# Two transformer blocks with attention, recurrent and convolution mixers and MLPs

A Trainium2 kernel in Tile, and a series of changes to it. Each change is traced through the code, then its result is given.

Activations stay in SBUF as 16 slabs of 128 features by 256 positions, and each weight chunk is loaded by DMA, split into a `hi` and a `lo` part and multiplied on the TensorEngine by activations that are split the same way. `group` accumulates up to 16 such tiles in one of two `mm` PSUM banks, and `scaled`, `residual` or an activation copy empties the bank. The recurrent, convolution and attention branches are Python generators in `side.q`; `side.turn()` advances them between weight chunks while credit lasts, so their instructions are interleaved with the matmuls. Python lists such as `ready`, `there`, `cq_sc` and `v_ok` keep a generator from tracing a read before its producer has been traced. On the chip the tracked accesses of each tile order the engines, and a limited number of slots per tag (three for `big`, four for `lg`, two for `aux`) bounds what is in flight.

## The inputs

The reference program's inputs, by name, type and shape:

~~~text
x: float32 [1, 256, 2048]
norm_mix_g: float32 [1, 2048]
w_in: float32 [1, 2048, 12296]
lru_conv_w: float32 [1, 4, 512]
lru_conv_b: float32 [1, 512]
lru_wr: float32 [1, 8, 64, 64]
lru_br: float32 [1, 512]
lru_wi: float32 [1, 8, 64, 64]
lru_bi: float32 [1, 512]
lru_lambda: float32 [1, 512]
pool_w: float32 [1, 4, 128, 128]
pool_scale: float32 [1, 512]
sconv_w: float32 [1, 3, 512]
q_norm_g: float32 [1, 64]
k_norm_g: float32 [1, 64]
forget_b: float32 [1, 8]
w_branch: float32 [1, 4, 512, 2048]
w_out: float32 [1, 2048, 2048]
norm_mlp_g: float32 [1, 2048]
w_mlp_up: float32 [1, 2048, 8192]
w_mlp_down: float32 [1, 8192, 2048]
norm1_g_2: float32 [1, 2048]
w_in_2: float32 [1, 2048, 3840]
a_q_g_2: float32 [1, 64]
a_k_g_2: float32 [1, 64]
conv_w_2: float32 [1, 31, 512]
conv_b_2: float32 [1, 512]
conv_ln_g_2: float32 [1, 512]
conv_ln_b_2: float32 [1, 512]
c_q_g_2: float32 [1, 64]
c_k_g_2: float32 [1, 64]
c_sinks_2: float32 [1, 16]
w_out_2: float32 [1, 2048, 2048]
norm2_g_2: float32 [1, 2048]
w_gate_2: float32 [1, 2048, 5632]
w_up_2: float32 [1, 2048, 5632]
w_down_2: float32 [1, 5632, 2048]
~~~

## The kernel

This version passes the check below.

~~~python
from contextlib import ExitStack
import numpy as np
import concourse.bass as bass
import concourse.tile as tile
from concourse import mybir
from concourse._compat import with_exitstack
F32 = mybir.dt.float32
F32R = mybir.dt.float32r
I32 = mybir.dt.int32
AF = mybir.ActivationFunctionType
ALU = mybir.AluOpType
AX = mybir.AxisListType
D = 2048
S = 256
FF1 = 8192
FF2 = 5632
BIG = 1.0e30
AHEAD = 120
RATE1 = 1.6
RATE2 = 1.0
RATE3 = 1.9
EPS = 1e-6
WINDOWS = (2, 4, 8, 16)
PACK = [
    ("g_mix", 16), ("g_mlp", 16), ("g_n1", 16), ("g_n2", 16),
    ("lru_cw", 16), ("lru_cb", 4), ("lru_br", 4), ("lru_bi", 4), ("lru_lam", 4),
    ("pool_scale", 4), ("sconv_w", 12), ("forget_b", 1),
    ("q_g", 1), ("k_g", 1), ("aq_g", 1), ("ak_g", 1), ("cq_g", 1), ("ck_g", 1),
    ("conv_w", 124), ("conv_b", 4), ("ln_g", 4), ("ln_b", 4), ("sinks", 16),
]
CONST = [
    ("ident", 128), ("m0", 128), ("m1", 256), ("ma0", 128), ("ma1", 256), ("mc1", 256),
    ("strip", 32), ("onehot", 8), ("gm", 6), ("cnt", 64),
]
def _offsets(spec):
    out, o = {}, 0
    for n, w in spec:
        out[n] = (o, w)
        o += w
    return out, o
PACK_AT, PACK_W = _offsets(PACK)
CONST_AT, CONST_W = _offsets(CONST)
class Side:
    def __init__(self, rate):
        self.rate, self.credit, self.q = rate, 0.0, []
    def add(self, g):
        self.q.append(g)
        return g
    def step(self, g):
        c = next(g, None)
        if c is None:
            self.q.remove(g)
        return c
    def turn(self):
        self.credit = min(self.credit + self.rate, 2 * self.rate)
        for g in list(self.q):
            if self.credit <= 0:
                break
            self.credit -= self.step(g) or 0.0
    def finish(self, *gens):
        while any(g in self.q for g in gens or list(self.q)):
            for g in list(gens or self.q):
                if g in self.q:
                    self.step(g)
@with_exitstack
def two_blocks(ctx: ExitStack, tc: tile.TileContext, a: dict, out: bass.AP):
    nc = tc.nc
    act, dve, pe, pool = nc.scalar, nc.vector, nc.tensor, nc.gpsimd
    const = ctx.enter_context(tc.tile_pool(name="const", bufs=1))
    big = ctx.enter_context(tc.tile_pool(name="big", bufs=3))
    rawp = ctx.enter_context(tc.tile_pool(name="rawp", bufs=4))
    hip = ctx.enter_context(tc.tile_pool(name="hip", bufs=3))
    lop = ctx.enter_context(tc.tile_pool(name="lop", bufs=3))
    t1 = ctx.enter_context(tc.tile_pool(name="t1", bufs=4))
    tiny = ctx.enter_context(tc.tile_pool(name="tiny", bufs=4))
    mmp = ctx.enter_context(tc.tile_pool(name="mmp", bufs=2, space=bass.MemoryType.PSUM))
    auxp = ctx.enter_context(tc.tile_pool(name="auxp", bufs=2, space=bass.MemoryType.PSUM))
    res = const.tile([128, 16, S], F32, name="res")
    pack = const.tile([128, PACK_W], F32, name="pack")
    con = const.tile([128, CONST_W], F32, name="con")
    ones = const.tile([128, 128], F32, name="ones")
    rb = const.tile([128, S], F32, name="rb")
    sqacc = const.tile([128, S], F32, name="sqacc")
    rc = const.tile([128, 2, 1], F32, name="rc")
    r2 = const.tile([128, 2, 1], F32, name="r2")
    def P(name, i=0, n=None):
        o, w = PACK_AT[name]
        return pack[:, o + i:o + i + (n or 1)]
    def C(name, i=0, n=None):
        o, w = CONST_AT[name]
        return con[:, o + i:o + i + (w if n is None else n)]
    ident = C("ident")
    side = Side(RATE1)
    def aux(shape, name):
        return auxp.tile(shape, F32, tag="aux", name=name)
    def tmp(name="tm"):
        return t1.tile([128, S], F32, tag="tm", name=name)
    def th_tile(name="th"):
        return t1.tile([128, S], F32, tag="th", name=name, bufs=6)
    def load(src, shape, ahead=AHEAD):
        raw = rawp.tile(shape, F32, tag="raw", name="raw")
        hi = hip.tile(shape, F32R, tag="hi", name="hi")
        lo = lop.tile(shape, F32R, tag="lo", name="lo")
        with tc.high_priority(offset=ahead):
            nc.sync.dma_start(out=raw, in_=src)
            act.activation(hi, raw, AF.Copy)
            dve.tensor_sub(lo, raw, hi)
        return hi, lo
    def k_tile(ps, hi, lo, x, first, last, wide):
        if wide:
            if last:
                pe.matmul(ps[:, :S], lo, x[:, :S], start=False, stop=False)
            pe.matmul(ps, hi, x, start=first, stop=last)
            if not last:
                pe.matmul(ps[:, :S], lo, x[:, :S], start=False, stop=False)
        else:
            pe.matmul(ps[:, :S], hi, x[:, :S], start=first, stop=False)
            pe.matmul(ps[:, :S], hi, x[:, S:], start=False, stop=False)
            pe.matmul(ps[:, :S], lo, x[:, :S], start=False, stop=last)
    def group(w, xs, wide, k0=0, ks=None, ps=None, part=(True, True), pre=None, cut=8):
        ks = list(range(16)) if ks is None else ks
        if ps is None:
            ps = mmp.tile([128, 512], F32, tag="mm", name="ps")
        for h in range(0, len(ks), cut):
            kk = ks[h:h + cut]
            n = len(kk)
            hi, lo = pre[h // cut] if pre else load(w[:, k0 + kk[0]:k0 + kk[0] + n], [128, n, 128])
            for i, k in enumerate(kk):
                k_tile(ps, hi[:, i], lo[:, i], xs[:, k], part[0] and h + i == 0, part[1] and h + i == len(ks) - 1, wide)
            side.turn()
        return ps
    def scaled(ps, r, out_ap, wide):
        if wide:
            s = tmp("s")
            act.activation(s, ps[:, S:], AF.Copy)
            dve.tensor_add(s, ps[:, :S], s)
            dve.tensor_mul(out_ap, s, r)
        else:
            dve.tensor_mul(out_ap, ps[:, :S], r)
    def split(dst, k, src):
        act.activation(dst[:, k, :S], src, AF.Copy)
        dve.tensor_sub(dst[:, k, S:], src, dst[:, k, :S])
    def split_scaled(dst, k, src, g, on_act=True):
        if on_act:
            act.activation(dst[:, k, :S], src, AF.Identity, scale=g)
        else:
            dve.tensor_scalar(dst[:, k, :S], src, g, None, op0=ALU.mult)
        dve.scalar_tensor_tensor(dst[:, k, S:], src, g, dst[:, k, :S], op0=ALU.mult, op1=ALU.subtract)
    def rsqrt(v, tile_):
        sh = tile_(I32)
        dve.tensor_scalar(sh, v.bitcast(I32), 1, None, op0=ALU.logical_shift_right)
        y0 = tile_(I32)
        dve.tensor_scalar(y0, sh, -1, 0x5F3759DF, op0=ALU.mult, op1=ALU.add)
        y = y0.bitcast(F32)
        for i in range(3):
            u = tile_(F32)
            dve.tensor_mul(u, y, y)
            dve.scalar_tensor_tensor(u, u, -0.5, v, op0=ALU.mult, op1=ALU.mult)
            z = tile_(F32)
            dve.scalar_tensor_tensor(z, u, 1.5, y, op0=ALU.add, op1=ALU.mult)
            y = z
        return y
    def log1p_exp_neg_abs(z, tile_, got):
        m, e, q = tile_(F32), tile_(F32), tile_(F32)
        dve.scalar_tensor_tensor(m, z, -1.0, z, op0=ALU.mult, op1=ALU.max)
        act.activation(e, m, AF.Exp, scale=-1.0)
        yield 0.35
        dve.tensor_scalar(m, e, 2.0, None, op0=ALU.add)
        dve.reciprocal(m, m)
        yield 2.3
        dve.tensor_mul(e, e, m)
        dve.tensor_mul(q, e, e)
        dve.tensor_scalar(m, q, 1.0 / 19, None, op0=ALU.mult)
        yield 1.0
        for c in (17, 15, 13, 11, 9, 7, 5, 3):
            dve.scalar_tensor_tensor(m, m, 1.0 / c, q, op0=ALU.add, op1=ALU.mult)
            if c % 4 == 3:
                yield 0.7
        dve.scalar_tensor_tensor(m, m, 1.0, e, op0=ALU.add, op1=ALU.mult)
        dve.tensor_scalar(m, m, 2.0, None, op0=ALU.mult)
        got.append(m)
        yield 0.6
    def tiny_rsqrt(v, n):
        return rsqrt(v, lambda dt: tiny.tile([128, 2, n], dt, tag="crs", name="crs", bufs=8))
    def columns(ps, tiles, rhs):
        n = rhs.shape[-1]
        for i, t in enumerate(tiles):
            for h in range(2):
                pe.matmul(ps[:, h, n * i:n * i + n], t[:, 128 * h:128 * h + 128], rhs, start=True, stop=True)
    def inv_rms(sq, width):
        ps = aux([128, 2, 1], "cps")
        columns(ps, [sq], ones[:, 0:1])
        v = tiny.tile([128, 2, 1], F32, tag="cv", name="v")
        dve.tensor_scalar(v, ps, 1.0 / width, EPS, op0=ALU.mult, op1=ALU.add)
        return tiny_rsqrt(v, 1)
    def head_rms(ps, n):
        v = tiny.tile([128, 2, n], F32, tag="hv", name="hv")
        for h in range(2):
            dve.tensor_scalar(v[:, h], ps[:, h], r2[:, h], EPS, op0=ALU.mult, op1=ALU.add)
        y = tiny_rsqrt(v, n)
        o = tiny.tile([128, 2, n], F32, tag="ho", name="ho")
        for h in range(2):
            dve.tensor_scalar(o[:, h], y[:, h], rc[:, h], None, op0=ALU.mult)
        return o
    def spread(c, name):
        pb = aux([128, S], name)
        for h in range(2):
            pe.matmul(pb[:, 128 * h:128 * h + 128], c[:, h].to_broadcast([128, 128]), ident, start=True, stop=True)
        return pb
    def norm():
        y = inv_rms(sqacc, D)
        dve.tensor_copy(rc, y)
        act.activation(rb, spread(y, "pb"), AF.Copy)
        dve.tensor_mul(r2, y, y)
    def square_in(r, first):
        if first:
            act.activation(sqacc, r, AF.Square)
        else:
            q = tmp("q")
            act.activation(q, r, AF.Square)
            dve.tensor_add(sqacc, sqacc, q)
    def residual(j, ps, scale, wide, g, dst, first):
        r = res[:, j]
        dve.scalar_tensor_tensor(r, ps[:, :S], scale, r, op0=ALU.mult, op1=ALU.add)
        if wide:
            dve.scalar_tensor_tensor(r, ps[:, S:], scale, r, op0=ALU.mult, op1=ALU.add)
        if g is not None:
            split_scaled(dst, j, r, g)
            square_in(r, first)
    def head_rows(tiles, pool_, got, there=None):
        n = len(tiles)
        while there is not None and len(there) < n - 2:
            yield 0.0
        ps = aux([2 * n, S], "hps")
        for j, t in enumerate(tiles):
            while there is not None and len(there) <= j:
                yield 0.0
            sq = tmp("sq")
            act.activation(sq, t, AF.Square)
            pe.matmul(ps, C("strip", 16 - 2 * j, 2 * n), sq, start=j == 0, stop=j == n - 1)
            if j % 2:
                yield 0.1
        rows = pool_.tile([2 * n, S], F32, tag=f"hrow{n}", name="hrow")
        act.activation(rows, ps, AF.Copy)
        yield 0.1
        ct = aux([128, 2, 2 * n], "ct")
        for h in range(2):
            pe.transpose(ct[:, h], rows[:, 128 * h:128 * h + 128], ident[0:2 * n, 0:2 * n])
        y = head_rms(ct, 2 * n)
        yield 1.4
        rt = aux([2 * n, S], "rt")
        for h in range(2):
            pe.transpose(rt[:, 128 * h:128 * h + 128], y[:, h], ident)
        act.activation(rows, rt, AF.Copy)
        got.append(rows)
        yield 0.1
    def head_scale(rows, j, pool_):
        ps = aux([128, S], "hsc")
        n = rows.shape[0]
        es = pool_.tile([n, 2, 64], F32, tag="es", name="es", bufs=2)
        pool.tensor_copy(es, ident[0:n, 2 * j:2 * j + 2].unsqueeze(2).to_broadcast([n, 2, 64]))
        pe.matmul(ps, es, rows, start=True, stop=True)
        return ps
    def scale_qk(qt, kt, g, rows, nq, pool_):
        for j in range(nq):
            dve.tensor_mul(qt[j], qt[j], head_scale(rows, j, pool_))
            dve.scalar_tensor_tensor(kt[j], kt[j], g, head_scale(rows, nq + j, pool_), op0=ALU.mult, op1=ALU.mult)
            yield 0.7
    def attn_head(att, h, qt, kt, v, m0, m1, dst, kd, ready, pair, scale=None, init=None, cum=None, sinks=None, pts=None, v_ok=True):
        while not ready():
            yield 0.0
        sc = scale() if scale is not None else None
        cm = cum() if cum is not None else None
        lg = auxp.tile([128, 512], F32, tag="lg", name="lg", bufs=4)
        sl = slice(64 * h, 64 * h + 64)
        seg = (slice(0, 128), slice(128, 384))
        for b in (1, 0):
            n = 128 * b + 128
            pe.matmul(lg[:, seg[b]], qt[sl, 128 * b:128 * b + 128], kt[sl, 0:n], start=True, stop=cm is None)
            if cm is not None:
                pe.matmul(lg[:, seg[b]], cm[0][:, 128 * b:128 * b + 128], cm[1][:, 0:n], start=False, stop=True)
        yield 0.2 if cm is not None else 0.0
        sp = att.tile([128, 384], F32, tag="sp", name="sp", bufs=4)
        mn = tiny.tile([128, 2], F32, tag="mn", name="mn", bufs=6)
        sm = tiny.tile([128, 2], F32, tag="sm", name="sm", bufs=6)
        for b in (1, 0):
            dve.tensor_tensor_reduce(
                sp[:, seg[b]], lg[:, seg[b]], (m0, m1)[b], 1.0 if sc is None else sc[:, b],
                3.0e38 if init is None else init, op0=ALU.add, op1=ALU.min, accum_out=mn[:, b:b + 1])
            act.activation(sp[:, seg[b]], sp[:, seg[b]], AF.Exp, bias=mn[:, b:b + 1], scale=-1.0, accum_out=sm[:, b:b + 1])
        yield 0.85
        if sinks is not None:
            dd = tiny.tile([128, 2], F32, tag="dd", name="dd")
            act.activation(dd, mn, AF.Exp, bias=sinks)
            dve.tensor_add(sm, sm, dd)
        rs = tiny.tile([128, 2], F32, tag="rcp", name="rcp", bufs=6)
        dve.reciprocal(rs, sm)
        for b in range(2):
            dve.tensor_scalar(sp[:, seg[b]], sp[:, seg[b]], rs[:, b:b + 1], None, op0=ALU.mult)
        yield 0.5
        if not pair:
            pair.append(att.tile([128, 2, 384], F32, tag="pts", name="pts", bufs=1 if cum is not None else 2) if pts is None else pts)
        pt = pair[0]
        for i in range(3):
            pe.transpose(lg[:, 128 * i:128 * i + 128], sp[:, 128 * i:128 * i + 128], ident)
        act.activation(pt[:, h], lg[:, 0:384], AF.Copy)
        pair.append(h)
        yield 0.0
        if h:
            while not v_ok or len(pair) < 3:
                yield 0.0
            o = lg[:, 0:S]
            for c0, p0, kb, st, en in ((0, 0, 0, True, True), (128, 128, 0, True, False), (128, 256, 1, False, True)):
                for i in range(2):
                    pe.matmul(o[64 * i:64 * i + 64, c0:c0 + 128], v(i, kb), pt[:, i, p0:p0 + 128], start=st, stop=en)
            split(dst, kd, o)
            yield 0.4
    def moving(w, xs, n):
        ps = [mmp.tile([128, 512], F32, tag="mm", name=f"mv{h}") for h in range(2)]
        for i in range(8):
            hi, lo = load(w[i], [128, 2, n])
            for k in range(2):
                kk = 2 * i + k
                for h in range(2):
                    xh = xs[:, kk, 128 * h:128 * h + 128]
                    xl = xs[:, kk, S + 128 * h:S + 128 * h + 128]
                    pe.matmul(ps[h][:, :n], xh, hi[:, k], start=kk == 0, stop=False)
                    pe.matmul(ps[h][:, :n], xh, lo[:, k], start=False, stop=False)
                    pe.matmul(ps[h][:, :n], xl, hi[:, k], start=False, stop=kk == 15)
            side.turn()
        return ps
    act.dma_start(out=pack, in_=a["pack"])
    wf = []
    for i in range(8):
        nc.sync.dma_start(out=res[:, 2 * i:2 * i + 2], in_=a["xT"][:, 2 * i:2 * i + 2])
        if i % 2 == 0:
            wf.append(load(a["w_f"][0][:, 2 * i:2 * i + 4], [128, 4, 128], 0))
    pool.memset(ones, 1.0)
    xs = big.tile([128, 16, 512], F32R, tag="big", name="xs")
    for k in range(16):
        split_scaled(xs, k, res[:, k], P("g_mix", k), on_act=k % 2 == 1)
    ph = ExitStack()
    ph1 = ph.enter_context(tc.tile_pool(name="ph1", bufs=1))
    def p1(name, dt=F32):
        return ph1.tile([128, S], dt, tag=name, name=name)
    ab = big.tile([128, 18, S], F32, tag="big", name="ab")
    q_t = [ab[:, j] for j in range(4)]
    k_t = [ab[:, 4 + j] for j in range(4)]
    v_t = ab[:, 8:12].rearrange("p (h c) t -> p h (c t)", h=2)
    wri = ab[:, 12:16].rearrange("p a (b c) -> p (a b) c", b=2)
    wpl = ab[:, 16:18].rearrange("p a (b c) -> p (a b) c", b=2)
    ps_f = group(a["w_f"][0], xs, False, pre=wf, cut=4)
    for i in range(8):
        sq2 = ph1.tile([128, 2, S], F32, tag="thr", name="sq2", bufs=2)
        act.activation(sq2, res[:, 2 * i:2 * i + 2], AF.Square)
        if i == 0:
            dve.tensor_add(sqacc, sq2[:, 0], sq2[:, 1])
        else:
            dve.tensor_add(sqacc, sqacc, sq2[:, 0])
            dve.tensor_add(sqacc, sqacc, sq2[:, 1])
    nc.sync.dma_start(out=con, in_=a["con"])
    ps_q = group(a["w_in"][20], xs, False)
    norm()
    cums = []
    def forget_gen():
        z = p1("u")
        scaled(ps_f, rb, z, False)
        dve.tensor_scalar(z, z, P("forget_b"), None, op0=ALU.add)
        yield 0.6
        l1 = []
        yield from log1p_exp_neg_abs(z, lambda dt: ph1.tile([128, S], dt, tag="rs", name="lf", bufs=4), l1)
        dve.scalar_tensor_tensor(z, z, 0.0, l1[0], op0=ALU.min, op1=ALU.subtract)
        yield 0.35
        cum = p1("tt")
        dve.tensor_tensor_scan(cum, ones[:, 0:1].to_broadcast([128, S]), z, 0.0, op0=ALU.mult, op1=ALU.add)
        chi = p1("av", F32R)
        act.activation(chi, cum, AF.Copy)
        dve.tensor_sub(cum, cum, chi)
        yield 0.9
        cl, cr = p1("cl", F32R), p1("cr")
        dve.tensor_scalar(z, chi, C("gm", 0, 1), C("gm", 2, 1), op0=ALU.mult, op1=ALU.add)
        dve.scalar_tensor_tensor(cl, cum, C("gm", 1, 1), z, op0=ALU.mult, op1=ALU.add)
        dve.tensor_scalar(z, chi, C("gm", 3, 1), C("gm", 5, 1), op0=ALU.mult, op1=ALU.add)
        dve.scalar_tensor_tensor(cr, cum, C("gm", 4, 1), z, op0=ALU.mult, op1=ALU.add)
        cums.extend((cl, cr))
        yield 1.1
    gqk = tiny.tile([128, 1], F32, tag="gqk", name="gqk")
    dve.scalar_tensor_tensor(gqk, P("q_g"), -0.125, P("k_g"), op0=ALU.mult, op1=ALU.mult)
    ready, v_ok = [], []
    def qk_gen(pool_, there, ready):
        rows = []
        yield from head_rows(q_t + k_t, pool_, rows, there)
        for c in scale_qk(q_t, k_t, gqk, rows[0], 4, pool_):
            ready.append(1)
            yield c
    there = []
    side.add(forget_gen())
    side.add(qk_gen(ph1, there, ready))
    act.activation(q_t[0], ps_q[:, :S], AF.Copy)
    there.append(0)
    for j in range(1, 8):
        act.activation(q_t[j] if j < 4 else k_t[j - 4], group(a["w_in"][20 + j], xs, False)[:, :S], AF.Copy)
        there.append(j)
    ys = big.tile([128, 16, 512], F32R, tag="big", name="ys")
    def head1(j, h, pair):
        def cum():
            crh = ph1.tile([128, S], F32R, tag="crh", name="crh", bufs=4)
            dve.tensor_scalar(crh, cums[1], C("onehot", 2 * j + h, 1), None, op0=ALU.mult)
            return cums[0], crh
        return attn_head(ph1, h, q_t[j], k_t[j], lambda i, kb: v_t[:, kb, 128 * j + 64 * i:128 * j + 64 * i + 64],
                         C("m0"), C("m1"), ys, 12 + j, lambda: len(ready) > j and cums, pair, cum=cum, v_ok=v_ok)
    for j in range(4):
        pair = []
        for h in range(2):
            side.add(head1(j, h, pair))
    mv = moving(a["w_v"], xs, 512)
    for h in range(2):
        act.activation(v_t[:, h], mv[h], AF.Identity, scale=rc[:, h])
    v_ok.append(1)
    nc.sync.dma_start(out=wri, in_=a["lru_w"])
    nc.sync.dma_start(out=wpl, in_=a["pool_w"])
    sp4 = tiny.tile([128, 4], F32, tag="sp4", name="sp4")
    l4 = []
    for _ in log1p_exp_neg_abs(P("lru_lam", 0, 4), lambda dt: tiny.tile([128, 4], dt, tag="l4", name="l4"), l4):
        pass
    dve.tensor_scalar(sp4, P("lru_lam", 0, 4), -1.0, 0.0, op0=ALU.mult, op1=ALU.max)
    dve.tensor_add(sp4, sp4, l4[0])
    dve.tensor_scalar(sp4, sp4, 4.0, None, op0=ALU.mult)
    sp4n = tiny.tile([128, 4], F32, tag="sp4n", name="sp4n")
    dve.tensor_scalar(sp4n, sp4, -1.0, None, op0=ALU.mult)
    hbr = tiny.tile([128, 8], F32, tag="hbr", name="hbr")
    dve.tensor_scalar(hbr, P("lru_br", 0, 8), 0.5, None, op0=ALU.mult)
    def lru_gen(j, xa):
        u = p1("u")
        act.activation(u, xa[:, 0:S], AF.Identity, scale=P("lru_cw", j), bias=P("lru_cb", j))
        for k in range(1, 4):
            dve.scalar_tensor_tensor(u, xa[:, k:k + S], P("lru_cw", 4 * k + j), u, op0=ALU.mult, op1=ALU.add)
        yield 1.05
        pr = aux([128, 2, S], "pr")
        thr = ph1.tile([128, 2, S], F32, tag="thr", name="thr", bufs=2)
        for i in range(2):
            pe.matmul(pr[:, i], wri[:, 4 * i + j], u, start=True, stop=True)
            act.activation(thr[:, i], pr[:, i], AF.Tanh, scale=0.5, bias=hbr[:, 4 * i + j:4 * i + j + 1])
        tt = p1("tt")
        act.activation(tt, thr[:, 0], AF.Tanh, scale=sp4[:, j:j + 1], bias=sp4[:, j:j + 1])
        av = p1("av")
        act.activation(av, thr[:, 0], AF.Exp, scale=sp4n[:, j:j + 1], bias=sp4n[:, j:j + 1])
        yield 0.05
        dve.scalar_tensor_tensor(u, thr[:, 1], 1.0, u, op0=ALU.add, op1=ALU.mult)
        dve.scalar_tensor_tensor(u, u, 0.5 ** 0.5, tt, op0=ALU.mult, op1=ALU.mult)
        dve.scalar_tensor_tensor(tt, tt, 1.0, tt, op0=ALU.add, op1=ALU.mult)
        yield 1.05
        y = rsqrt(tt, lambda dt: ph1.tile([128, S], dt, tag="rs", name="rs", bufs=4))
        yield 3.4
        dve.tensor_mul(u, u, y)
        dve.tensor_tensor_scan(tt, av, u, 0.0, op0=ALU.mult, op1=ALU.add)
        split(ys, j, tt)
        yield 1.2
    def pool_gen(j, xp):
        win = WINDOWS[j]
        cur, sh = xp, 1
        while sh < win:
            nx = ph1.tile([128, S + 16], F32, tag="pad2", name="nx", bufs=2)
            if 2 * sh < win:
                pool.memset(nx[:, 0:16], 0.0)
            o = 16 if 2 * sh >= win else sh
            dve.tensor_add(nx[:, o:], cur[:, o:], cur[:, o - sh:S + 16 - sh])
            cur, sh = nx, 2 * sh
        yield 0.35 * (j + 1)
        pl = p1("u")
        dve.scalar_tensor_tensor(pl[:, 16:], cur[:, 32:], 1.0 / win, xp[:, 32:], op0=ALU.mult, op1=ALU.subtract)
        dve.tensor_mul(pl[:, :16], cur[:, 16:32], C("cnt", 16 * j, 16))
        dve.tensor_sub(pl[:, :16], pl[:, :16], xp[:, 16:32])
        yield 0.5
        pp = aux([128, S], "pp")
        pe.matmul(pp, wpl[:, j], pl, start=True, stop=True)
        split_scaled(ys, 4 + j, pp, P("pool_scale", j))
        yield 0.35
    def sconv_gen(j, zc, gb):
        cv = p1("u")
        act.activation(cv, zc[:, 0:S], AF.Identity, scale=P("sconv_w", j))
        for k in range(1, 3):
            dve.scalar_tensor_tensor(cv, zc[:, k:k + S], P("sconv_w", 4 * k + j), cv, op0=ALU.mult, op1=ALU.add)
        dve.tensor_mul(cv, cv, gb)
        yield 1.05
        split(ys, 8 + j, cv)
        yield 0.35
    seq = []
    def in_turn(n):
        for i in range(n):
            while len(seq) <= i:
                yield 0.0
            yield from seq[i]
    side.add(in_turn(12))
    for j in range(4):
        xa = ph1.tile([128, S + 3], F32, tag="pad", name="xa", bufs=3)
        pool.memset(xa[:, 0:3], 0.0)
        scaled(group(a["w_in"][j], xs, False), rb, xa[:, 3:], False)
        seq.append(lru_gen(j, xa))
    for j in range(4):
        zc = ph1.tile([128, S + 2], F32, tag="pad", name="zc", bufs=3)
        pool.memset(zc[:, 0:2], 0.0)
        gc = th_tile("gc")
        scaled(group(a["w_in"][12 + j], xs, False), rb, gc, False)
        xc = th_tile("xc")
        scaled(group(a["w_in"][16 + j], xs, False), rb, xc, False)
        dve.tensor_mul(zc[:, 2:], gc, xc)
        gb = th_tile("gb")
        scaled(group(a["w_in"][8 + j], xs, False), rb, gb, False)
        seq.append(sconv_gen(j, zc, gb))
    for j in range(4):
        xp = ph1.tile([128, S + 16], F32, tag="pad", name="xp", bufs=3)
        pool.memset(xp[:, 0:16], 0.0)
        scaled(group(a["w_in"][4 + j], xs, False), rb, xp[:, 16:], False)
        seq.append(pool_gen(j, xp))
    mg = None
    for j in range(16):
        ths = []
        for n in (3, 0, 2, 1):
            g = th_tile()
            scaled(group(a["w_g"][16 * n + j], xs, True), rb, g, True)
            act.activation(g, g, AF.Tanh, scale=0.5)
            ths.append(g)
        if j == 0:
            side.finish()
            ph.close()
            mg = big.tile([128, 16, 512], F32R, tag="big", name="mg")
        for hb in range(2):
            hi, lo = load(a["w_b"][j][:, 8 * hb:8 * hb + 8], [128, 8, 128])
            for i in range(2):
                n = (3, 0, 2, 1)[2 * hb + i]
                pb = auxp.tile([128, S], F32, tag="lg", name="pbr", bufs=4)
                for k in range(4):
                    k_tile(pb, hi[:, 4 * i + k], lo[:, 4 * i + k], ys[:, 4 * n + k], k == 0, k == 3, False)
                g = ths[2 * hb + i]
                dve.scalar_tensor_tensor(g, g, 1.0, pb, op0=ALU.add, op1=ALU.mult)
                if hb or i:
                    dve.tensor_add(ths[0], ths[0], g)
        split(mg, j, ths[0])
    xs = big.tile([128, 16, 512], F32R, tag="big", name="xs1")
    for j in range(16):
        residual(j, group(a["w_out"][j], mg, True), 0.5, True, P("g_mlp", j), xs, j == 0)
    norm()
    def up1(c):
        t = big.tile([128, 16, 512], F32R, tag="big", name="a1")
        for i in range(16):
            u = tmp("uu")
            scaled(group(a["w_up"][16 * c + i], xs, True), rb, u, True)
            dve.scalar_tensor_tensor(u, u, 0.0, u, op0=ALU.max, op1=ALU.mult)
            split(t, i, u)
        return t
    def down1(c, t):
        last = c == 3
        nx = big.tile([128, 16, 512], F32R, tag="big", name="xs2") if last else None
        for j in range(16):
            residual(j, group(a["w_down"][j], t, True, k0=16 * c), 1.0, True, P("g_n1", j) if last else None, nx, j == 0)
        return nx
    ts = {0: up1(0), 1: up1(1)}
    down1(0, ts[0])
    ts[2] = up1(2)
    down1(1, ts[1])
    ts[3] = up1(3)
    down1(2, ts[2])
    xs = down1(3, ts[3])
    norm()
    W2 = a["w_in2"]
    mix = big.tile([128, 16, 512], F32R, tag="big", name="mix")
    ph = ExitStack()
    ph2 = ph.enter_context(tc.tile_pool(name="ph2", bufs=1))
    cwh = ph2.tile([128, 124], F32, name="cwh")
    dve.tensor_scalar(cwh, P("conv_w", 0, 124), 0.5, None, op0=ALU.mult)
    lnh = ph2.tile([128, 8], F32, name="lnh")
    dve.tensor_scalar(lnh, P("ln_g", 0, 8), 0.5, None, op0=ALU.mult)
    onesw = ph2.tile([128, 128], F32, name="onesw")
    pool.memset(onesw, 1.0 / 512)
    nsk = ph2.tile([128, 16], F32, name="nsk")
    dve.tensor_scalar(nsk, P("sinks", 0, 16), -1.0, None, op0=ALU.mult)
    yb = ph2.tile([128, 4, S], F32, name="yb")
    ab = big.tile([128, 31, S], F32, tag="big", name="ab2")
    q_t = [ab[:, j] for j in range(4)]
    k_t = [ab[:, 4 + j] for j in range(4)]
    v_t = ab[:, 8:12].rearrange("p (h c) t -> p h (c t)", h=2)
    cq_t, ckp = ab[:, 12:20], ab[:, 20:22]
    ptx = ph2.tile([128, 3, S], F32, name="ptx")
    pt_t = [x.rearrange("p a t -> p (a t)").rearrange("p (h x) -> p h x", h=2)
            for x in (ab[:, 22:25], ab[:, 25:28], ab[:, 28:31], ptx)]
    side.rate = RATE2
    hps = []
    def conv_gen(j):
        while len(hps) <= j:
            yield 0.0
        hp = hps[j]
        y = yb[:, j]
        act.activation(y, hp[:, 0:S], AF.Identity, scale=cwh[:, j:j + 1], bias=P("conv_b", j))
        for k in range(1, 31):
            dve.scalar_tensor_tensor(y, hp[:, k:k + S], cwh[:, 4 * k + j:4 * k + j + 1], y, op0=ALU.mult, op1=ALU.add)
            if k % 2 == 0:
                yield 0.7
    def ln_gen():
        for j in range(4):
            yield from conv_gen(j)
        mu = aux([128, S], "mu")
        for j in range(4):
            pe.matmul(mu, onesw, yb[:, j], start=j == 0, stop=j == 3)
        yield 0.05
        va = ph2.tile([128, S], F32, name="va")
        for j in range(4):
            dve.tensor_sub(yb[:, j], yb[:, j], mu)
            if j == 0:
                act.activation(va, yb[:, j], AF.Square)
            else:
                q = tmp("vq")
                act.activation(q, yb[:, j], AF.Square)
                dve.tensor_add(va, va, q)
            yield 0.7
        lc = inv_rms(va, 512)
        yield 1.0
        lb = spread(lc, "lb")
        act.activation(va, lb, AF.Copy)
        yield 0.05
        for j in range(4):
            y = yb[:, j]
            dve.tensor_mul(y, y, va)
            act.activation(y, y, AF.Identity, scale=lnh[:, j:j + 1], bias=lnh[:, 4 + j:5 + j])
            th = ph2.tile([128, S], F32, tag="lth", name="lth")
            act.activation(th, y, AF.Tanh)
            dve.scalar_tensor_tensor(y, th, 1.0, y, op0=ALU.add, op1=ALU.mult)
            split(mix, 4 + j, y)
            yield 1.05
    for j in range(4):
        hp = ph2.tile([128, S + 30], F32, tag="hp", name="hp", bufs=4)
        pool.memset(hp[:, 0:30], 0.0)
        th = th_tile("thc")
        scaled(group(W2[16 + j], xs, False), rb, th, False)
        act.activation(th, th, AF.Tanh, scale=0.5)
        bu = th_tile("bu")
        scaled(group(W2[12 + j], xs, False), rb, bu, False)
        dve.scalar_tensor_tensor(hp[:, 30:], th, 1.0, bu, op0=ALU.add, op1=ALU.mult)
        hps.append(hp)
        if j == 0:
            g_conv = side.add(ln_gen())
    gqk = tiny.tile([128, 1], F32, tag="gqk", name="gqk2")
    dve.scalar_tensor_tensor(gqk, P("aq_g"), -0.125, P("ak_g"), op0=ALU.mult, op1=ALU.mult)
    ready, v_ok = [], []
    def head_a(j, h, pair):
        return attn_head(ph2, h, q_t[j], k_t[j], lambda i, kb: v_t[:, kb, 128 * j + 64 * i:128 * j + 64 * i + 64],
                         C("ma0"), C("ma1"), mix, j, lambda: len(ready) > j, pair, pts=pt_t[j], v_ok=v_ok)
    there = []
    side.add(qk_gen(ph2, there, ready))
    for j in range(4):
        pair = []
        for h in range(2):
            side.add(head_a(j, h, pair))
    for j in range(8):
        act.activation(q_t[j] if j < 4 else k_t[j - 4], group(W2[j], xs, False)[:, :S], AF.Copy)
        there.append(j)
    side.rate = RATE3
    ckr = ph2.tile([128, S], F32, name="ckr")
    act.activation(ckr, group(W2[28], xs, False)[:, :S], AF.Copy)
    gck = tiny.tile([128, 1], F32, tag="gck", name="gck")
    dve.scalar_tensor_tensor(gck, P("cq_g"), -0.125, P("ck_g"), op0=ALU.mult, op1=ALU.mult)
    ck_ok, cq_ok, cq_sc = [], [], []
    def ck_gen():
        rows = []
        yield from head_rows([ckr], ph2, rows)
        hs = head_scale(rows[0], 0, ph2)
        dve.scalar_tensor_tensor(ckr, ckr, gck, hs, op0=ALU.mult, op1=ALU.mult)
        for g in range(2):
            for h in range(2):
                pool.dma_start(out=ckp[64 * h:64 * h + 64, g], in_=ckr[64 * g:64 * g + 64])
        ck_ok.append(1)
        yield 0.4
    side.add(ck_gen())
    cvr = th_tile("cvr")
    scaled(group(W2[29], xs, False), rb, cvr, False)
    cvt = ph2.tile([128, 2, 128], F32, name="cvt")
    ptv = aux([128, 2, 128], "ptv")
    for h in range(2):
        pe.transpose(ptv[:, h], cvr[:, 128 * h:128 * h + 128], ident)
    act.activation(cvt, ptv, AF.Copy)
    def cq_gen(j):
        while len(cq_ok) < j + 2:
            yield 0.0
        sqs = []
        for i in range(2):
            sq = tmp("sqc")
            act.activation(sq, cq_t[:, j + i], AF.Square)
            sqs.append(sq)
        yield 0.0
        ps = aux([128, 2, 4], "cqs")
        columns(ps, sqs, C("strip", 16, 2))
        o = ph2.tile([128, 2, 4], F32, tag="cqo", name="cqo", bufs=2)
        dve.tensor_copy(o, head_rms(ps, 4))
        cq_sc.append(o)
        yield 1.3
    def head_c(j, h, pair):
        g = j // 4
        i = 2 * (j % 2) + h
        n = 2 * j + h
        return attn_head(ph2, h, cq_t[:, j], ckp[:, g], lambda _, kb: cvt[:, kb, 64 * g:64 * g + 64],
                         C("m0"), C("mc1"), mix, 8 + j, lambda: ck_ok and len(cq_sc) > j // 2, pair,
                         scale=lambda: cq_sc[j // 2][:, :, i:i + 1], init=nsk[:, n:n + 1], sinks=P("sinks", n, 1))
    g_c = []
    for j in range(0, 8, 2):
        g_c.append(side.add(cq_gen(j)))
        for i in (j, j + 1):
            pair = []
            g_c += [side.add(head_c(i, h, pair)) for h in range(2)]
    for j in range(8):
        act.activation(cq_t[:, j], group(W2[20 + j], xs, False)[:, :S], AF.Copy)
        cq_ok.append(j)
    mv = moving(a["w_av"], xs, 512)
    for h in range(2):
        act.activation(v_t[:, h], mv[h], AF.Identity, scale=rc[:, h])
    v_ok.append(1)
    side.finish(*g_c)
    pso = [group(a["w_out2"][j], mix, False, ks=list(range(8, 16)), part=(True, False)) for j in range(2)]
    side.finish(g_conv)
    for j in range(2):
        group(a["w_out2"][j], mix, False, ks=list(range(4, 8)), ps=pso[j], part=(False, False))
    side.finish()
    ph.close()
    xs = big.tile([128, 16, 512], F32R, tag="big", name="xs3")
    for j in range(2):
        group(a["w_out2"][j], mix, False, ks=list(range(0, 4)), ps=pso[j], part=(False, True))
        residual(j, pso[j], 1.0, False, P("g_n2", j), xs, j == 0)
    for j in range(2, 16):
        residual(j, group(a["w_out2"][j], mix, True), 1.0, True, P("g_n2", j), xs, False)
    norm()
    CH = (16, 16, 12)
    OFF = (0, 16, 32)
    def up2(c):
        t = big.tile([128, 16, 512], F32R, tag="big", name="a2")
        for i in range(CH[c]):
            jj = OFF[c] + i
            g = th_tile("gg")
            scaled(group(a["w_gate2"][jj], xs, True), rb, g, True)
            th = th_tile("th2")
            act.activation(th, g, AF.Tanh, scale=0.5)
            dve.scalar_tensor_tensor(g, th, 1.0, g, op0=ALU.add, op1=ALU.mult)
            u = th_tile("u2")
            scaled(group(a["w_up2"][jj], xs, True), rb, u, True)
            dve.tensor_mul(u, u, g)
            split(t, i, u)
        return t
    def down2(c, t):
        for j in range(16):
            residual(j, group(a["w_down2"][j], t, True, k0=OFF[c], ks=list(range(CH[c]))), 0.5, True, None, None, False)
            if c == 2:
                nc.sync.dma_start(out=out[j], in_=res[:, j])
    d0 = up2(0)
    d1 = up2(1)
    down2(0, d0)
    d2 = up2(2)
    down2(1, d1)
    down2(2, d2)
def _tiles(w):
    k, n = w.shape
    return np.ascontiguousarray(w.reshape(k // 128, 128, n // 128, 128).transpose(2, 1, 0, 3))
def _moving(w):
    k, n = w.shape
    return np.ascontiguousarray(w.reshape(8, 2, 128, n).transpose(0, 2, 1, 3))
def _cols(v):
    v = np.asarray(v)
    return v.reshape(-1, v.shape[-1] // 128, 128).transpose(2, 0, 1).reshape(128, -1)
def _constants():
    q = np.arange(128)[:, None]
    k = np.arange(128)[None, :]
    c = np.zeros((128, CONST_W), np.float32)
    def put(name, v):
        o, w = CONST_AT[name]
        c[:, o:o + w] = v
    put("ident", np.eye(128))
    caus = np.where(k <= q, 0.0, BIG)
    put("m0", caus)
    put("m1", np.concatenate([np.zeros((128, 128)), caus], 1))
    def dil(d):
        n = ((d >= 0) & (d <= 128)).astype(int) + ((d >= 0) & (d % 4 == 0) & (d <= 512)) + ((d >= 0) & (d % 16 == 0) & (d <= 2048))
        return np.where(n > 0, -np.log(np.maximum(n, 1)), BIG)
    put("ma0", dil(q - k))
    put("ma1", np.concatenate([dil(q + 128 - k), dil(q - k)], 1))
    put("mc1", np.concatenate([np.where(q + 128 - k <= 127, 0.0, BIG), caus], 1))
    strip = np.zeros((128, 32))
    strip[:64, 16] = 1.0 / 64
    strip[64:, 17] = 1.0 / 64
    put("strip", strip)
    p = np.arange(128)
    put("onehot", (p[:, None] % 32) == np.arange(8)[None, :])
    g = [(p // 32 == i) & (p % 32 < 8) for i in range(4)]
    put("gm", np.stack([-1.0 * g[0], -1.0 * g[1], g[2] | g[3], g[2], g[3], g[0] | g[1]], 1).astype(np.float32))
    t = np.arange(16)
    put("cnt", np.tile(np.concatenate([1.0 / np.minimum(t + 1, w) for w in WINDOWS])[None], (128, 1)))
    return c
def _arrays(i):
    f = {k: np.asarray(v) for k, v in i.items()}
    w = f["w_in"][0]
    o = {}
    o["xT"] = np.ascontiguousarray(f["x"][0].T.reshape(16, 128, S).transpose(1, 0, 2))
    o["w_in"] = _tiles(w[:, :3584])
    wf = np.zeros((D, 128), np.float32)
    for g in range(4):
        wf[:, 32 * g:32 * g + 8] = w[:, 4096:4104]
    o["w_f"] = _tiles(wf)
    o["w_v"] = _moving(w[:, 3584:4096])
    o["w_g"] = _tiles(w[:, 4104:])
    o["w_b"] = _tiles(f["w_branch"][0][[3, 0, 2, 1]].reshape(D, D))
    o["w_out"] = _tiles(f["w_out"][0])
    o["w_up"] = _tiles(f["w_mlp_up"][0])
    o["w_down"] = _tiles(f["w_mlp_down"][0])
    w2 = f["w_in_2"][0]
    o["w_in2"] = _tiles(w2)
    o["w_av"] = _moving(w2[:, 1024:1536])
    o["w_out2"] = _tiles(f["w_out_2"][0])
    o["w_gate2"] = _tiles(f["w_gate_2"][0])
    o["w_up2"] = _tiles(f["w_up_2"][0])
    o["w_down2"] = _tiles(f["w_down_2"][0])
    blk = np.zeros((128, 8, 128), np.float32)
    for i_, nm in enumerate(("lru_wr", "lru_wi")):
        for j in range(4):
            for h in range(2):
                blk[64 * h:64 * h + 64, 4 * i_ + j, 64 * h:64 * h + 64] = f[nm][0, 2 * j + h]
    o["lru_w"] = blk
    o["pool_w"] = np.ascontiguousarray(f["pool_w"][0].transpose(1, 0, 2))
    pk = np.zeros((128, PACK_W), np.float32)
    def put(name, v):
        s, n = PACK_AT[name]
        pk[:, s:s + n] = v
    put("g_mix", _cols(f["norm_mix_g"][0]))
    put("g_mlp", _cols(f["norm_mlp_g"][0]))
    put("g_n1", _cols(f["norm1_g_2"][0]))
    put("g_n2", _cols(f["norm2_g_2"][0]))
    put("lru_cw", _cols(f["lru_conv_w"][0]))
    put("lru_cb", _cols(f["lru_conv_b"][0]))
    put("lru_br", _cols(f["lru_br"][0]))
    put("lru_bi", _cols(f["lru_bi"][0]))
    put("lru_lam", _cols(f["lru_lambda"][0]))
    put("pool_scale", _cols(f["pool_scale"][0]))
    put("sconv_w", _cols(f["sconv_w"][0]))
    fb = np.zeros((128, 1), np.float32)
    for g in range(4):
        fb[32 * g:32 * g + 8, 0] = f["forget_b"][0]
    put("forget_b", fb)
    for n, s in (("q_g", "q_norm_g"), ("k_g", "k_norm_g"), ("aq_g", "a_q_g_2"), ("ak_g", "a_k_g_2"), ("cq_g", "c_q_g_2"), ("ck_g", "c_k_g_2")):
        put(n, np.concatenate([f[s][0], f[s][0]])[:, None])
    put("conv_w", _cols(f["conv_w_2"][0]))
    put("conv_b", _cols(f["conv_b_2"][0]))
    put("ln_g", _cols(f["conv_ln_g_2"][0]))
    put("ln_b", _cols(f["conv_ln_b_2"][0]))
    put("sinks", np.broadcast_to(f["c_sinks_2"][0][None], (128, 16)))
    o["pack"] = pk
    o["con"] = _constants()
    return o
def kernel(**inputs):
    import concourse.bacc as _bacc
    import concourse.tile as _tile
    from concourse.bass_utils import run_bass_kernel_spmd as _run
    nc = _bacc.Bacc("TRN2", target_bir_lowering=False, num_devices=1)
    arrays, args = {}, {}
    for name, v in _arrays(inputs).items():
        arrays[f"in_{name}_dram"] = v
        args[name] = nc.dram_tensor(f"in_{name}_dram", v.shape, F32, kind="ExternalInput").ap()
    out = nc.dram_tensor("out_0_dram", (16, 128, S), F32, kind="ExternalOutput").ap()
    with _tile.TileContext(nc) as tc:
        two_blocks(tc, args, out)
    r = _run(nc, [arrays], core_ids=[0])
    got = np.asarray(r.results[0]["out_0_dram"]).reshape(D, S).T
    return np.ascontiguousarray(got)[None]
~~~

## The check

Each version is built for the chip and then run in the instruction-level simulator with its race detector on. The run must end, and the outputs must be finite and agree with the reference within bounds. A version can fail by a data race (a PSUM bank conflict among them), a semaphore race, a deadlock, NaN or inf, wrong values, a read of memory that it has not written, or a refusal by the build. The simulator fills memory that was never written with NaN and refuses most reads of bytes that still belong to an earlier tile. Tile gives a tile its slot at its first write; tiles of one tag take their slots in the order in which the code first writes them, while other ready work may be reordered; a deadlock over slots is found when the kernel is built.

## Change 1, to the kernel above

~~~diff
--- before.py
+++ after.py
@@ -19,6 +19,7 @@
 RATE1 = 1.6
 RATE2 = 1.0
 RATE3 = 1.9
+PACED = ('ln_gen', 'cq_gen', 'attn_head')
 EPS = 1e-6
 WINDOWS = (2, 4, 8, 16)
 PACK = [
@@ -41,13 +42,18 @@
 PACK_AT, PACK_W = _offsets(PACK)
 CONST_AT, CONST_W = _offsets(CONST)
 class Side:
-    def __init__(self, rate):
+    def __init__(self, rate, tc, cuts):
         self.rate, self.credit, self.q = rate, 0.0, []
+        self.tc, self.cuts = tc, cuts
     def add(self, g):
         self.q.append(g)
         return g
     def step(self, g):
-        c = next(g, None)
+        if g.__name__ in PACED:
+            with self.tc.issue_after(self.cuts[-1]):
+                c = next(g, None)
+        else:
+            c = next(g, None)
         if c is None:
             self.q.remove(g)
         return c
@@ -90,7 +96,8 @@
         o, w = CONST_AT[name]
         return con[:, o + i:o + i + (w if n is None else n)]
     ident = C("ident")
-    side = Side(RATE1)
+    cuts = []
+    side = Side(RATE1, tc, cuts)
     def aux(shape, name):
         return auxp.tile(shape, F32, tag="aux", name=name)
     def tmp(name="tm"):
@@ -104,7 +111,7 @@
         with tc.high_priority(offset=ahead):
             nc.sync.dma_start(out=raw, in_=src)
             act.activation(hi, raw, AF.Copy)
-            dve.tensor_sub(lo, raw, hi)
+            cuts.append(dve.tensor_sub(lo, raw, hi).ins)
         return hi, lo
     def k_tile(ps, hi, lo, x, first, last, wide):
         if wide:
@@ -309,7 +316,7 @@
         if h:
             while not v_ok or len(pair) < 3:
                 yield 0.0
-            o = lg[:, 0:S]
+            o = (lg if pts is None else auxp.tile([128, 512], F32, tag="lg", name="lgo", bufs=4))[:, 0:S]
             for c0, p0, kb, st, en in ((0, 0, 0, True, True), (128, 128, 0, True, False), (128, 256, 1, False, True)):
                 for i in range(2):
                     pe.matmul(o[64 * i:64 * i + 64, c0:c0 + 128], v(i, kb), pt[:, i, p0:p0 + 128], start=st, stop=en)
@@ -387,15 +394,15 @@
     gqk = tiny.tile([128, 1], F32, tag="gqk", name="gqk")
     dve.scalar_tensor_tensor(gqk, P("q_g"), -0.125, P("k_g"), op0=ALU.mult, op1=ALU.mult)
     ready, v_ok = [], []
-    def qk_gen(pool_, there, ready):
+    def qk_gen(pool_, qt, kt, there, ready):
         rows = []
-        yield from head_rows(q_t + k_t, pool_, rows, there)
-        for c in scale_qk(q_t, k_t, gqk, rows[0], 4, pool_):
+        yield from head_rows(qt + kt, pool_, rows, there)
+        for c in scale_qk(qt, kt, gqk, rows[0], len(qt), pool_):
             ready.append(1)
             yield c
     there = []
     side.add(forget_gen())
-    side.add(qk_gen(ph1, there, ready))
+    side.add(qk_gen(ph1, q_t, k_t, there, ready))
     act.activation(q_t[0], ps_q[:, :S], AF.Copy)
     there.append(0)
     for j in range(1, 8):
@@ -639,21 +646,6 @@
         hps.append(hp)
         if j == 0:
             g_conv = side.add(ln_gen())
-    gqk = tiny.tile([128, 1], F32, tag="gqk", name="gqk2")
-    dve.scalar_tensor_tensor(gqk, P("aq_g"), -0.125, P("ak_g"), op0=ALU.mult, op1=ALU.mult)
-    ready, v_ok = [], []
-    def head_a(j, h, pair):
-        return attn_head(ph2, h, q_t[j], k_t[j], lambda i, kb: v_t[:, kb, 128 * j + 64 * i:128 * j + 64 * i + 64],
-                         C("ma0"), C("ma1"), mix, j, lambda: len(ready) > j, pair, pts=pt_t[j], v_ok=v_ok)
-    there = []
-    side.add(qk_gen(ph2, there, ready))
-    for j in range(4):
-        pair = []
-        for h in range(2):
-            side.add(head_a(j, h, pair))
-    for j in range(8):
-        act.activation(q_t[j] if j < 4 else k_t[j - 4], group(W2[j], xs, False)[:, :S], AF.Copy)
-        there.append(j)
     side.rate = RATE3
     ckr = ph2.tile([128, S], F32, name="ckr")
     act.activation(ckr, group(W2[28], xs, False)[:, :S], AF.Copy)
@@ -709,6 +701,22 @@
     for j in range(8):
         act.activation(cq_t[:, j], group(W2[20 + j], xs, False)[:, :S], AF.Copy)
         cq_ok.append(j)
+    gqk = tiny.tile([128, 1], F32, tag="gqk", name="gqk2")
+    dve.scalar_tensor_tensor(gqk, P("aq_g"), -0.125, P("ak_g"), op0=ALU.mult, op1=ALU.mult)
+    ready, v_ok = [], []
+    def head_a(j, h, pair):
+        return attn_head(ph2, h, q_t[j], k_t[j], lambda i, kb: v_t[:, kb, 128 * j + 64 * i:128 * j + 64 * i + 64],
+                         C("ma0"), C("ma1"), mix, j, lambda: len(ready) > j, pair, pts=pt_t[j], v_ok=v_ok)
+    for j in (0, 2):
+        there = []
+        side.add(qk_gen(ph2, q_t[j:j + 2], k_t[j:j + 2], there, ready))
+        for i in (j, j + 1):
+            pair = []
+            for h in range(2):
+                side.add(head_a(i, h, pair))
+        for i in (j, j + 1, j + 4, j + 5):
+            act.activation(q_t[i] if i < 4 else k_t[i - 4], group(W2[i], xs, False)[:, :S], AF.Copy)
+            there.append(i)
     mv = moving(a["w_av"], xs, 512)
     for h in range(2):
         act.activation(v_t[:, h], mv[h], AF.Identity, scale=rc[:, h])
@@ -745,7 +753,7 @@
         return t
     def down2(c, t):
         for j in range(16):
-            residual(j, group(a["w_down2"][j], t, True, k0=OFF[c], ks=list(range(CH[c]))), 0.5, True, None, None, False)
+            residual(j, group(a["w_down2"][j], t, (c, j) != (2, 15), k0=OFF[c], ks=list(range(CH[c]))), 0.5, (c, j) != (2, 15), None, None, False)
             if c == 2:
                 nc.sync.dma_start(out=out[j], in_=res[:, j])
     d0 = up2(0)
~~~

The change queues paced side work behind `load`'s latest `tensor_sub`, gives `head_a` a separate `lgo` tile, moves its work after `cq_t` in two halves, and makes the last `down2` group narrow. Two things are to be checked: whether the two `qk_gen` runs can share the one `hrow4` slot and `ready` in head order, and whether the `lg` and `lgo` tiles get their four slots without a cycle.

With two tiles each in `qt` and `kt`, both runs use tag `hrow4`, one slot of `ph2`. Counting credit, the first run ends its squares in the fifth of the second half's eight turns. Stepped once a turn, it scales head 0 in the first turn of `moving` and head 1 in the second. The second run needs four entries in its own `there`, so its `rows` copy falls in that second turn, behind the first run in `side.q`. The slot thus waits on `head_scale` matmuls already traced, whose `aux` tiles precede the second `ct`. The first run appends twice to `ready`, so entries three and four stand for heads 2 and 3.

A `head_a` tile `lg` ends with its copy into `pt_t[j]`, part of `ab2` or `ptx`, and needs no `v_t`. `lgo` is first written after `v_ok` and waits for earlier tiles of the tag. Their reductions and transposes use four `sp` slots, written in the same order. `v_t` comes from `mmp`, so every wait points to an earlier tile, and each `issue_after` edge to a `tensor_sub` already traced.

Verdict: it passes the check.

Result: the version passed the check.

## Change 2, on top of change 1

~~~diff
--- before.py
+++ after.py
@@ -49,11 +49,7 @@
         self.q.append(g)
         return g
     def step(self, g):
-        if g.__name__ in PACED:
-            with self.tc.issue_after(self.cuts[-1]):
-                c = next(g, None)
-        else:
-            c = next(g, None)
+        c = next(g, None)
         if c is None:
             self.q.remove(g)
         return c
~~~

The change makes `Side.step` advance every generator with a plain `next(g, None)`, so `issue_after` is no longer entered and `PACED` and `cuts` have no reader. Two things are to be checked: whether every ordering that the paced generators' results need is carried by tile dependencies alone, and whether the `lg`, `sp` and `aux` slots can be granted in first-write order without those edges.

`issue_after` adds a NoSync edge on the Vector engine, which fixes a place in the queue and signals nothing. What the paced generators write, such as `sp`, `mn`, `yb`, `va` and `mix`, lies in pool tiles whose reads and writes are tracked. The conditions between generators are Python lists read while tracing: `v_ok.append(1)` follows the activations into `v_t`, and `ready.append(1)` follows the scaling of `qt[j]` and `kt[j]`. Each reader is traced after its writer, and the tracked tile orders the pair.

`next(g, None)` returns the same costs, so the code order of first writes stands. A `head_a` tile `lg` ends with its own copy into `pt_t[j]`; `lgo` comes after `v_ok` and ends with `split`. Four `sp` slots follow the order of the heads' `lg` tiles and are freed by the transposes. In `aux`, the second run's `hps` keeps one of two slots until its `rows` copy, which waits for the first run's `head_scale` tiles; those pass through the other slot. No request for a slot waits on a tile first written after it.

Verdict: it passes the check.

Result: the version passed the check.

## Change 3, on top of change 1

~~~diff
--- before.py
+++ after.py
@@ -19,6 +19,7 @@
 RATE1 = 1.6
 RATE2 = 1.0
 RATE3 = 1.9
+PEBACK = -1
 PACED = ('ln_gen', 'cq_gen', 'attn_head')
 EPS = 1e-6
 WINDOWS = (2, 4, 8, 16)
@@ -44,13 +45,16 @@
 class Side:
     def __init__(self, rate, tc, cuts):
         self.rate, self.credit, self.q = rate, 0.0, []
-        self.tc, self.cuts = tc, cuts
+        self.tc, self.cuts, self.ends = tc, cuts, []
     def add(self, g):
         self.q.append(g)
         return g
     def step(self, g):
         if g.__name__ in PACED:
-            with self.tc.issue_after(self.cuts[-1]):
+            with ExitStack() as st:
+                st.enter_context(self.tc.issue_after(self.cuts[-1]))
+                if PEBACK >= 0:
+                    st.enter_context(self.tc.issue_after(self.ends[-1 - PEBACK]))
                 c = next(g, None)
         else:
             c = next(g, None)
@@ -117,13 +121,12 @@
         if wide:
             if last:
                 pe.matmul(ps[:, :S], lo, x[:, :S], start=False, stop=False)
-            pe.matmul(ps, hi, x, start=first, stop=last)
-            if not last:
-                pe.matmul(ps[:, :S], lo, x[:, :S], start=False, stop=False)
+            e = pe.matmul(ps, hi, x, start=first, stop=last)
+            return e if last else pe.matmul(ps[:, :S], lo, x[:, :S], start=False, stop=False)
         else:
             pe.matmul(ps[:, :S], hi, x[:, :S], start=first, stop=False)
             pe.matmul(ps[:, :S], hi, x[:, S:], start=False, stop=False)
-            pe.matmul(ps[:, :S], lo, x[:, :S], start=False, stop=last)
+            return pe.matmul(ps[:, :S], lo, x[:, :S], start=False, stop=last)
     def group(w, xs, wide, k0=0, ks=None, ps=None, part=(True, True), pre=None, cut=8):
         ks = list(range(16)) if ks is None else ks
         if ps is None:
@@ -133,7 +136,8 @@
             n = len(kk)
             hi, lo = pre[h // cut] if pre else load(w[:, k0 + kk[0]:k0 + kk[0] + n], [128, n, 128])
             for i, k in enumerate(kk):
-                k_tile(ps, hi[:, i], lo[:, i], xs[:, k], part[0] and h + i == 0, part[1] and h + i == len(ks) - 1, wide)
+                e = k_tile(ps, hi[:, i], lo[:, i], xs[:, k], part[0] and h + i == 0, part[1] and h + i == len(ks) - 1, wide)
+            side.ends.append(e.ins)
             side.turn()
         return ps
     def scaled(ps, r, out_ap, wide):
@@ -316,7 +320,7 @@
         if h:
             while not v_ok or len(pair) < 3:
                 yield 0.0
-            o = (lg if pts is None else auxp.tile([128, 512], F32, tag="lg", name="lgo", bufs=4))[:, 0:S]
+            o = lg[:, 0:S]
             for c0, p0, kb, st, en in ((0, 0, 0, True, True), (128, 128, 0, True, False), (128, 256, 1, False, True)):
                 for i in range(2):
                     pe.matmul(o[64 * i:64 * i + 64, c0:c0 + 128], v(i, kb), pt[:, i, p0:p0 + 128], start=st, stop=en)
~~~

The change records the last matmul of each chunk of `group` in `side.ends`, adds an `issue_after` on it that is off at `PEBACK = -1`, and makes `attn_head` write its output into `lg` again. Two things are to be checked: whether each `lg` slot held until `v_ok` can be released without waiting on work queued for that slot, and whether `k_tile` returns its final matmul on both branches with the accumulation order intact.

In the second block, head `h == 1` of pair `j` now keeps its `lg` tile from the logits until `split`. That release needs `v_t`, `pt_t[j]` and `mix`. `v_t` is filled from two `mm` banks that `moving` writes from `xs` and loaded weights, so no `lg` slot stands behind it. `pt_t[j]` needs the copies of both heads, and head `h == 0` writes its `lg` first, since it stands ahead in `side.q` under the same `ready` test. Pairs 0 and 1 fill the four slots; the two `h == 0` tiles free theirs after their copies, and pair 2 takes them. Every release needs only its own tile and earlier ones.

In `k_tile`, a wide tile that is not last issues `hi` and returns `lo`; a last one issues `lo` first and returns `hi` with `stop=True`. The narrow branch returns its third matmul, which carries `stop=last`. `start=first` stays on the first matmul of tile 0. `e.ins` thus always has a matmul, and `PEBACK = -1` leaves `self.ends` unread.

Verdict: it passes the check.

Result: the version passed the check.

## Change 4, on top of change 3

~~~diff
--- before.py
+++ after.py
@@ -320,7 +320,7 @@
         if h:
             while not v_ok or len(pair) < 3:
                 yield 0.0
-            o = lg[:, 0:S]
+            o = (lg if pts is None else auxp.tile([128, 512], F32, tag="lg", name="lgo", bufs=4))[:, 0:S]
             for c0, p0, kb, st, en in ((0, 0, 0, True, True), (128, 128, 0, True, False), (128, 256, 1, False, True)):
                 for i in range(2):
                     pe.matmul(o[64 * i:64 * i + 64, c0:c0 + 128], v(i, kb), pt[:, i, p0:p0 + 128], start=st, stop=en)
@@ -337,7 +337,8 @@
                     xl = xs[:, kk, S + 128 * h:S + 128 * h + 128]
                     pe.matmul(ps[h][:, :n], xh, hi[:, k], start=kk == 0, stop=False)
                     pe.matmul(ps[h][:, :n], xh, lo[:, k], start=False, stop=False)
-                    pe.matmul(ps[h][:, :n], xl, hi[:, k], start=False, stop=kk == 15)
+                    e = pe.matmul(ps[h][:, :n], xl, hi[:, k], start=False, stop=kk == 15)
+            side.ends.append(e.ins)
             side.turn()
         return ps
     act.dma_start(out=pack, in_=a["pack"])
~~~

The change gives heads with `pts` a separate `lgo` tile under tag `lg` for their output, and makes `moving` append its last matmul of each step to `side.ends`. Two things are to be checked: whether `lgo` can get one of the four `lg` slots without waiting on a tile whose release depends on it, and whether `e` in `moving` names an issued matmul with `start` and `stop` unchanged.

Each head of `head_a` passes `pts=pt_t[j]`, a slice of `ab2` or `ptx`, so its `lg` tile is last read by the copy `act.activation(pt[:, h], lg[:, 0:384], AF.Copy)`, and that copy needs no `v_t`. Only heads with `h == 1` write `lgo`, and only after `v_ok`. The slot for `lgo` comes from an earlier tile of the tag. That tile ends with such a copy, with the `split` of an earlier `lgo`, or, for `head_c`, with a `split` of its own `lg` fed by `cvt`. The `sp` tiles between have four slots and are written in the order of the heads. `lgo` itself needs `v_t`, which comes from the two `mm` banks. None of these waits for a later `lg` or `lgo`.

In `moving`, `k` and `h` each run over two values, so after every `i` the name `e` holds the matmul for `k = 1`, `h = 1`. The call keeps `stop=kk == 15`, the first matmul of each bank keeps `start=kk == 0`, and `side.ends.append(e.ins)` runs eight times per call of `moving`.

Verdict: it passes the check.

Result: the version passed the check.
